# A change to a kernel

A Trainium2 kernel in raw Bass. Each change is traced through the code before it is run; then its result is given, and at the end why.

## The inputs

From the reference program:

~~~python
D_MODEL = 2048
BATCH = 1
SEQ = 256
DEPTH = 2
MEM_LEN = 256
EPS = 1e-6
ROPE_THETA = 10000.0
POOL_WINDOWS = (2, 4, 8, 16)
POOL_GROUPS = len(POOL_WINDOWS)
POOL_GC = D_MODEL // POOL_GROUPS
N_HEADS = 16
HEAD_DIM = D_MODEL // N_HEADS
IDX_HEADS = 16
IDX_DIM = 64
TOPK_MAX = 256
Q_BLOCK = 128
X_HEADS = 4
X_HEAD_DIM = 128
FFN_HIDDEN = ((8 * D_MODEL + 3 * 256 - 1) // (3 * 256)) * 256
ATTN_SPLITS = (N_HEADS * HEAD_DIM, HEAD_DIM, HEAD_DIM, IDX_HEADS * IDX_DIM, IDX_DIM, IDX_HEADS)
ATTN_IN = sum(ATTN_SPLITS)
N_POOL_LAYERS = (DEPTH + 1) // 2
N_ATTN_LAYERS = DEPTH // 2
HEAD_DIM_2 = 64
HALF_DIM = HEAD_DIM_2 // 2
N_MIXERS = 4
N_HEADS_PER_MIXER = 8
MIX_WIDTH = N_MIXERS * N_HEADS_PER_MIXER * HEAD_DIM_2
IN_COLS = 4 * MIX_WIDTH + N_HEADS_PER_MIXER
N_QK_NORMED = 3
RMS_EPS = 1e-6
DILATED_SEGMENTS = ((128, 1), (512, 4), (2048, 16))
MOBA_BLOCK = 256
MOBA_TOPK = 3
MOBA_Q_CHUNK = 64
NEG = -1e30
SCALE = HEAD_DIM_2 ** -0.5
_drawn_inputs = setup_inputs
def setup_inputs(seed=0):
    out = dict(first_inputs(seed))
    for name, value in second_inputs(seed + 1).items():
        if name != "x":
            out[name + "_2"] = value
    return out
def setup_inputs(seed=0):
    import zlib
    import numpy as np
    out = dict(_drawn_inputs(seed))
    spreads = {}
    factors = {'norm_xattn': 7.207,
     'norm_memory': 5.672,
     'norm_gain_2': 4.979,
     'q_norm_gain_2': 8.0,
     'k_norm_gain_2': 8.0}
    for name, (base, spread) in spreads.items():
        noise = np.random.default_rng([zlib.crc32(name.encode()), seed]).standard_normal(out[name].shape)
        drawn = base * np.exp(spread * noise) if base else spread * noise
        out[name] = jnp.asarray(drawn.astype(out[name].dtype))
    for name, factor in factors.items():
        out[name] = (out[name] * factor).astype(out[name].dtype)
    return out
~~~

## The kernel

This version passes the check below. Parts that the changes do not touch are left out, as marked.

~~~python
import numpy as np
import concourse.bass as bass
from concourse import mybir
from concourse.alu_op_type import AluOpType as ALU
from contextlib import ExitStack
F32 = mybir.dt.float32
F32R = mybir.dt.float32r
I32 = mybir.dt.int32
ACT = mybir.ActivationFunctionType
AX = mybir.AxisListType
P = 128
SEQ = 256
TB = SEQ // P
D = 2048
KT = D // P
# ... lines 16 to 21 left out
CB = 512
UK = 2
NS = 4
THETA = 10000.0
# ... lines 26 to 29 left out
WINDOWS = (2, 4, 8, 16)
class Linear:
    def __init__(self, u0, wview, kts, pairs, cols, per_pair=2, width=CB):
        self.u0, self.w, self.kts, self.pairs, self.cols = u0, wview, kts, pairs, cols
        self.per_pair, self.width = per_pair, width
        self.units = len(kts[0]) // UK
        self.body = per_pair * self.units
        self.u1 = u0 + pairs * self.body
def program(nc, a):
    ctx = ExitStack()
    with ctx:
# ... lines 41 to 46 left out
        def at(name, shape, off, dt=F32):
            return nc.alloc_sbuf_tensor_at(name, [P] + list(shape), dt, offset=off)
        def new(name, shape, dt=F32):
            off = top[0]
            top[0] += (4 * int(np.prod(shape)) + 31) // 32 * 32
            assert top[0] <= base + slab_bytes, (name, top[0] - base - slab_bytes)
            return at(name, shape, off, dt)
        x = new("x", [TB, D])
        actT_hi = new("actT_hi", [KT, SEQ], F32R)
        actT_lo = new("actT_lo", [KT, SEQ], F32R)
        w_raw = new("w_raw", [NS, UK * CB])
        w_hi = new("w_hi", [NS, UK * CB], F32R)
        w_lo = new("w_lo", [NS, UK * CB], F32R)
        SG = top[0]
        sg = new("sg", [TB, CB])
        hid = new("hid", [TB, CB])
        U = top[0]
# ... lines 64 to 67 left out
        band = at("band", [4, 2, SEQ], U + 16384)
# ... lines 69 to 95 left out
        ident = new("ident", [P])
        causal = new("causal", [TB, SEQ])
        dilated = new("dilated", [TB, SEQ])
        tri = new("tri", [2 * P])
# ... lines 100 to 103 left out
        gcols = new("gcols", [len(GAINS), KT])
# ... lines 105 to 108 left out
        TABLES = top[0]
# ... lines 110 to 113 left out
        rr = new("rr", [96])
        rt = new("rt", [96])
        rmem = new("rmem", [TB])
        rx = new("rx", [TB])
        fing = new("fing", [KT])
        nmx = new("nmx", [3, 4])
# ... lines 120 to 133 stand in the diff
        turnA = at("turnA", [256], SG + 1024)
        turnB = at("turnB", [256], SG + 3072)
        ropeA = at("ropeA", [1024], U + 32768)
        ropeB = at("ropeB", [1024], U + 36864)
        kidup = at("kidup", [TB, P], SCR)
        ixr = at("ixr", [2, 4, SEQ], SCR + 2048)
# ... lines 140 to 142 left out
        ps = ctx.enter_context(nc.psum_tensor("ps", [P, 8, 512], F32))
        w_loaded = [sem(f"w_loaded{s}") for s in range(NS)]
        w_hi_done = sem("w_hi_done")
        w_lo_done = sem("w_lo_done")
        w_used = sem("w_used")
        acc_free = [sem("acc_even_free"), sem("acc_odd_free")]
        row0_used = sem("row0_used")
# ... lines 150 to 153 left out
        ident_in = sem("ident_in")
# ... lines 155 to 195 left out
        lf_done = sem("lf_done")
        cum_done = sem("cum_done")
        ncum_done = sem("ncum_done")
# ... lines 199 to 209 left out
        def add(name, wview, kts, pairs, cols, per_pair=2, width=CB):
# ... lines 211 to 253 left out
        def turns(eng, li, body, alone=0):
# ... lines 255 to 272 left out
        def load_linear(sp, name):
            li = L[name]
            def body(i):
                for b in range(li.per_pair):
                    c0 = li.cols(i)[b]
                    for j in range(li.units):
# ... lines 279 to 283 left out
                        if v >= NS:
                            sp.wait_ge(w_lo_done, v - NS + 1 + i * li.body)
# ... lines 286 to 290 left out
        def act_split(act, us, i=0, body=0, first=False):
# ... lines 292 to 294 left out
            act.wait_ge(w_loaded[v % NS], 16 * (v // NS + 1) + i * (16 * body // NS))
            if not first:
                act.wait_ge(w_used, us + 1 + i * body)
            nc.scalar.activation(w_hi[:, v % NS], w_raw[:, v % NS], ACT.Copy).then_inc(w_hi_done, 1)
        def dve_split(dve, us, i=0, body=0, first=False):
# ... lines 300 to 302 left out
            dve.wait_ge(w_hi_done, v + 1 + i * body)
            nc.vector.tensor_tensor(w_lo[:, v % NS], w_raw[:, v % NS], w_hi[:, v % NS].bitcast(F32),
                                    ALU.subtract).then_inc(w_lo_done, 1)
        def split_turns(eng, split, name, evac=None, mid=None, turn_x=None, unroll=False):
            li = L[name]
            who = "act" if split is act_split else "dve"
            def body(i):
                for b in range(li.per_pair):
                    for j in range(li.units):
                        us = li.u0 + b * li.units + j
                        last = evac and j == li.units - 1
                        if isinstance(i, int):
                            split(eng, us + i * li.body)
                        else:
                            split(eng, us, i, li.body)
# ... lines 318 to 320 left out
                        if last:
                            evac(i, b, li.u0 + (b + 1) * li.units + i * li.body)
                    if turn_x:
                        owed[who].append((1, lambda i=i, b=b: turn_x(i, b)))
            turns(eng, li, body, li.pairs if unroll or turn_x else 1 if owed[who] else 0)
        def pe_linear(pe, name, hi, lo, ready, ready0, k_off=0, mid=None, turned=None, unroll=False, rows=0):
            li = L[name]
            def body(i):
                for b in range(li.per_pair):
                    half = half_of(name, b)
                    h0 = half0[name][half] + sum(half_of(name, c) == half for c in range(b))
                    if h0 >= 1:
                        pe.wait_ge(acc_free[half], h0 + i * blocks_in(name, half))
# ... lines 334 to 354 stand in the diff
                        pay("pe", j)
# ... lines 356 to 368 stand in the diff
                        elif j == 0:
# ... lines 370 to 381 stand in the diff
            li = L[f"rest{l}"]
            for e in range(NREST):
                for j in range(li.units):
                    us = li.u0 + e * li.units + j
                    if j == li.units - 1:
                        func = ACT.Silu if REST[e] >= 12 else ACT.Copy
                        act.wait_ge(row0_used, NREST * l + e + 1)
                        nc.scalar.activation(pall[:, REST[e], 0], ps[:, 0], func, scale=rx[:, 0:1])\
                            .then_inc(row_free[0], 1)
                        act.wait_ge(w_used, us + 1)
                        nc.scalar.activation(pall[:, REST[e], 1], ps[:, 1], func, scale=rx[:, 1:2])\
                            .then_inc(row_free[1], 1)
                    act_split(act, us)
                    mid(8 * e + j)
        def dve_rest(dve, l, mid):
            li = L[f"rest{l}"]
            for t in range(li.body):
# ... lines 399 to 403 left out
        def alink(ins):
            act_n[0] += 1
            ins.then_inc(act_step, 1)
            nc.scalar.wait_ge(act_step, act_n[0])
        def amark(ins):
            act_n[0] += 1
            ins.then_inc(act_step, 1)
        def vmark(ins):
            dve_n[0] += 1
            ins.then_inc(dve_step, 1)
        def vlink(ins):
            dve_n[0] += 1
            ins.then_inc(dve_step, 1)
            nc.vector.wait_ge(dve_step, dve_n[0])
# ... lines 418 to 422 left out
        def act_norm_steps(act, name, src):
            n = NORMS.index(name)
            def squares(h):
# ... lines 426 to 434 left out
                nc.scalar.activation(junk[:, h], src[:, h], ACT.Square, accum_out=ss[:, h:h + 1]).then_inc(sq_done, 1)
# ... lines 436 to 450 left out
        def dve_norm_steps(dve, name):
            n = NORMS.index(name)
            def variance():
                dve.wait_ge(sq_done, TB * (n + 1))
                nc.vector.tensor_scalar(nv[:, 0:TB], ss[:, 0:TB], 1.0 / D, EPS, ALU.mult, ALU.add).then_inc(var_done, 1)
# ... lines 456 to 503 left out
        def pe_turn(pe, name, src, ready, count, pool=False, part=None):
# ... lines 505 to 508 left out
            for c in range(*(part or (chunks,))):
                if src is pall and c == 6:
                    pe.wait_ge(y_last, TSY[name])
                if t0 + c >= 4:
                    pe.wait_ge(t_lo_done, t0 + c - 3)
                for kk in range(2):
# ... lines 515 to 524 stand in the diff
                            tile = (pall[:, k // 4, h, (k % 4) * P:(k % 4 + 1) * P] if src is pall else
                                    src[:, h, k * P:(k + 1) * P])
                            mm = nc.tensor.transpose(ps[:, 4 + c % 4, o:o + P], tile, ident[:])
                mm.then_inc(t_done, 1)
        def act_turn(act, name, gain=None, hi=None, k_off=0, part=None):
            t0, chunks = TS[name]
            hi = actT_hi if hi is None else hi
            if gain:
                act.wait_ge(gcols_in, 16)
            for c in range(*(part or (chunks,))):
                act.wait_ge(t_done, t0 + c + 1)
                k = 2 * c + k_off
                if gain is None:
                    nc.scalar.activation(hi[:, k:k + 2], ps[:, 4 + c % 4].rearrange("p (k t) -> p k t", k=2),
                                         ACT.Copy).then_inc(t_hi_done, 1)
                    continue
                g = GAINS.index(gain)
                for kk in range(2):
                    ins = nc.scalar.activation(hi[:, k + kk], ps[:, 4 + c % 4, kk * SEQ:(kk + 1) * SEQ], ACT.Copy,
                                               scale=gcols[:, g, 2 * c + kk:2 * c + kk + 1])
                ins.then_inc(t_hi_done, 1)
        def dve_turn(dve, name, gain=None, hi=None, lo=None, k_off=0, part=None):
            t0, chunks = TS[name]
            hi, lo = (actT_hi, actT_lo) if hi is None else (hi, lo)
            for c in range(*(part or (chunks,))):
                dve.wait_ge(t_hi_done, t0 + c + 1)
                k = 2 * c + k_off
                if gain is None:
                    nc.vector.tensor_tensor(lo[:, k:k + 2], ps[:, 4 + c % 4].rearrange("p (k t) -> p k t", k=2),
                                            hi[:, k:k + 2].bitcast(F32), ALU.subtract).then_inc(t_lo_done, 1)
                    continue
                g = GAINS.index(gain)
                for kk in range(2):
                    ins = nc.vector.scalar_tensor_tensor(
# ... lines 559 to 561 left out
                ins.then_inc(t_lo_done, 1)
        def block_no(name, i, b):
            return b if name == "pool" else 2 * i + b
        def pe_turn_x(pe, name, turned, i, b):
# ... lines 566 to 574 left out
            for c in range(2):
                for kk in range(2):
                    for h in range(TB):
                        o = kk * SEQ + h * P
                        k = 2 * c + kk
                        mm = nc.tensor.transpose(ps[:, 4 + 2 * p + c, o:o + P], stg[p][:, h, k * P:(k + 1) * P], ident[:])
                mm.then_inc(t_done, 1)
# ... lines 582 to 585 left out
        def act_turn_x(act, name, turned, i, b):
            t0 = TS[turned][0]
            e = block_no(name, i, b)
            for c in range(2):
                act.wait_ge(t_done, t0 + 2 * e + c + 1)
                for kk in range(2):
                    k = 2 * c + kk
                    ins = nc.scalar.activation(actT_hi[:, bass.ds(4 * e + k, 1)].rearrange("p o t -> p (o t)"),
                                               ps[:, 4 + 2 * (b % 2) + c, kk * SEQ:(kk + 1) * SEQ], ACT.Copy,
                                               scale=gain_of(turned, e, k))
                ins.then_inc(t_hi_done, 1)
        def dve_turn_x(dve, name, turned, i, b):
            t0 = TS[turned][0]
            e = block_no(name, i, b)
            for c in range(2):
                dve.wait_ge(t_hi_done, t0 + 2 * e + c + 1)
                for kk in range(2):
                    k = 2 * c + kk
                    ins = nc.vector.scalar_tensor_tensor(
# ... lines 605 to 608 left out
                ins.then_inc(t_lo_done, 1)
        def ready_of(name):
            return lambda b, j: TS[name][0] + (2 * b if name == "mix0" else 0) + j + 1
        def acc(half, w=CB):
            return ps[:, 2 * half:2 * half + 2, 0:w]
        def act_copy_out(act, name, dst, scale, rstd_at, last=True, mid=None, func=ACT.Copy, unroll=False):
            li = L[name]
            def evac(i, b, used):
# ... lines 617 to 619 left out
                for tb in range(TB):
                    ins = nc.scalar.activation(out[:, tb], ps[:, 2 * half_of(name, b) + tb, 0:li.width], func,
                                               scale=scale[:, tb:tb + 1])
                ins.then_inc(acc_free[half_of(name, b)], 1)
            split_turns(act, act_split, name, evac, mid, unroll=unroll)
            if last:
                for half in range(2):
                    n = half0[name][half] + li.pairs * blocks_in(name, half)
                    if n:
                        act.wait_ge(acc_free[half], n)
                act.sem_inc(proj_done, 1)
        def dve_add_out(dve, name, turned):
            li = L[name]
            pool = name == "pool"
            def evac(i, b, used):
# ... lines 635 to 642 left out
                if pool:
                    sc = pscale[:, c0:c0 + CB].rearrange("p (o n) -> p o n", o=1).broadcast_to([P, TB, CB])
                    vlink(nc.vector.tensor_tensor(stg[b % 2][:], acc(b % 2), sc, ALU.mult))
                    nc.vector.tensor_tensor(stg[b % 2][:], xb, stg[b % 2][:], ALU.add).then_inc(stg_done, 1)
                else:
                    nc.vector.tensor_tensor(stg[b % 2][:], xb, acc(b % 2), ALU.add).then_inc(stg_done, 1)
# ... lines 649 to 653 left out
        def pool_copies(pool, name):
            li = L[name]
            def body(i):
                for b in range(li.per_pair):
# ... lines 658 to 660 left out
                    nc.gpsimd.tensor_copy(x[:, :, bass.ds(c0, CB)], stg[b % 2][:]).then_inc(x_copied, 1)
            turns(pool, li, body)
        def dve_last(dve, name):
            li = L[name]
            def evac(i, b, used):
                dve.wait_ge(w_used, used)
                xb = x[:, :, bass.ds(li.cols(i)[b], CB)]
                nc.vector.tensor_tensor(xb, xb, acc(b % 2), ALU.add).then_inc(acc_free[b % 2], 1)
            split_turns(dve, dve_split, name, evac)
        NH = HID // CB
        def turn_c(eng, l, body):
            body(0, True)
            with eng.Fori(1, NH) as i:
                body(i, False)
        AFTER_FFN = ("mix1", "final")
        def pe_ffn(pe, l):
            li = L[f"fin{l}"]
            h0 = NH * l
            def transposes(i):
                pe.wait_ge(hid_done, h0 + i)
                for j in range(4):
                    for h in range(TB):
                        mm = nc.tensor.transpose(ps[:, 4 + j // 2, (j % 2) * SEQ + h * P:(j % 2) * SEQ + (h + 1) * P],
                                                 hid[:, h, j * P:(j + 1) * P], ident[:])
                mm.then_inc(ht_done, 1)
            def body(i, first):
                for b in range(2):
# ... lines 688 to 691 left out
                            pe.wait_ge(silu_done, h0 + i)
                    else:
                        if first:
                            pe.wait_ge(acc_free[1], half0[f"fin{l}"][1])
                        else:
                            pe.wait_ge(hid_done, h0 + i)
# ... lines 698 to 714 stand in the diff
                        if b == 0 and first:
                            pay("pe", j)
            turn_c(pe, l, body)
            owed["pe"].append((2, lambda: transposes(NH)))
            pe.wait_ge(silu_done, h0 + NH)
            pe_linear(pe, f"fout{l}", hidT_hi, hidT_lo, ht_lo_done, lambda b, j: h0 + min(NH, j // 2 + 1),
                      turned=AFTER_FFN[l])
        def act_ffn(act, l):
            li = L[f"fin{l}"]
            h0 = NH * l
            def hi_part(i):
                act.wait_ge(ht_done, h0 + i)
                nc.scalar.activation(hidT_hi[:, bass.ds(4 * i - 4, 4)],
                                     ps[:, 4:6].rearrange("p b (j t) -> p (b j) t", j=2), ACT.Copy)\
                    .then_inc(ht_hi_done, 1)
            def body(i, first):
                for b in range(2):
                    for j in range(li.units):
                        act_split(act, li.u0 + b * li.units + j, i, li.body)
# ... lines 734 to 737 left out
                    if b == 0:
# ... lines 739 to 743 left out
                        for tb in range(TB):
                            ins = nc.scalar.activation(sg[:, tb], ps[:, tb], ACT.Silu, scale=rx[:, tb:tb + 1])
                        ins.then_inc(silu_done, 1)
# ... lines 747 to 749 left out
        def dve_ffn(dve, l):
# ... lines 751 to 758 left out
            def body(i, first):
# ... lines 760 to 767 left out
                dve.wait_ge(w_used, li.u0 + (i + 1) * li.body)
                if not (l == 0 and first):
                    dve.wait_ge(ht_done, h0 + i)
                for tb in range(TB):
                    ins = nc.vector.scalar_tensor_tensor(out=hid[:, tb], in0=ps[:, 2 + tb], scalar=rx[:, tb:tb + 1],
                                                         in1=sg[:, tb], op0=ALU.mult, op1=ALU.mult)
                ins.then_inc(hid_done, 1)
# ... lines 775 to 781 left out
        SLOT = (0, 2, 1, 3)
        def pe_job(pe, job, psum=0):
# ... lines 784 to 790 left out
            for t, (src, col) in enumerate(job["src"]):
                mm = nc.tensor.transpose(ps[:, psum + col // 512, col % 512:col % 512 + P], src, ident[:])
            mm.then_inc(qt_done, 1)
        def act_job(act, job, psum=0):
            act.wait_ge(qt_done, job["n"] + 1)
            w = job["width"]
            nc.scalar.activation(job["dst"], ps[:, psum:psum + 2].rearrange("p b n -> p (b n)")[:, 0:w]
                                 if w > 512 else ps[:, psum, 0:w], ACT.Copy).then_inc(qt_copied, 1)
        def pe_scores(pe, un):
            n, nk = un["n"], un["keys"]
            pe.wait_ge(qt_copied, un["jobs"])
            if n >= 1:
# ... lines 803 to 813 stand in the diff
        def dve_scores(dve, un):
            n, nk = un["n"], un["keys"]
            dve.wait_ge(sc_done, n + 1)
            if n >= 3:
                dve.wait_ge(pt_done, n - 2)
            out = S(n)[:, :, 0:nk]
            if un["mask"] is None:
                nc.vector.tensor_scalar(out, scores_ps(nk), un["scale"], None, ALU.mult).then_inc(sc_read, 1)
            else:
                m = un["mask"].rearrange("p (o n) -> p o n", o=1).broadcast_to([P, 4, nk])
                nc.vector.scalar_tensor_tensor(out=out, in0=scores_ps(nk), scalar=un["scale"], in1=m,
                                               op0=ALU.mult, op1=ALU.add).then_inc(sc_read, 1)
            dve.wait_ge(sc_read, n + 1)
            nc.vector.tensor_reduce(nmx[:, n % 3], out, AX.X, ALU.max, negate=True).then_inc(mx_done, 1)
        def act_exp(act, un):
            n, nk = un["n"], un["keys"]
            act.wait_ge(mx_done, n + 1)
            for h in range(4):
                s = SLOT[h]
                ins = nc.scalar.activation(S(n)[:, s, 0:nk], S(n)[:, s, 0:nk], ACT.Exp,
                                           bias=nmx[:, n % 3, s:s + 1], accum_out=sums[:, n % 4, h:h + 1])
            ins.then_inc(p_done, 1)
        def pe_probs(pe, un):
# ... lines 837 to 840 left out
            for h in range(4):
                for kb in range(nb):
                    t = h * nb + kb
                    mm = nc.tensor.transpose(ps[:, 4 + t // 4, (t % 4) * P:(t % 4 + 1) * P],
                                             S(n)[:, SLOT[h], kb * P:(kb + 1) * P], ident[:])
            mm.then_inc(pt_done, 1)
        def act_probs(act, un):
# ... lines 848 to 851 left out
            src = ps[:, 4:4 + nb]
            dst = PT[:, n % 2].rearrange("p a b n -> p (a b n)")[:, 0:nb * 512].rearrange("p (b n) -> p b n", b=nb)
            nc.scalar.activation(dst, src, ACT.Copy).then_inc(pt_copied, 1)
        def pe_values(pe, un):
# ... lines 856 to 860 left out
            for h in range(4):
                for kb in range(nb):
                    t = h * nb + kb
                    mm = nc.tensor.matmul(ps[:, 6 + n % 2, h * hd:(h + 1) * hd], pt[:, t * P:(t + 1) * P],
                                          un["v"](h, kb), start=(kb == 0), stop=(kb == nb - 1))
            mm.then_inc(pv_done, 1)
        def dve_out(dve, un):
# ... lines 868 to 872 left out
            nc.vector.tensor_tensor(un["out"], o, r, ALU.mult).then_inc(o_done, 1)
# ... lines 874 to 887 left out
        def act_attend(act, units, extra=None):
# ... lines 889 to 901 left out
        def dve_attend(dve, units, extra=None):
# ... lines 903 to 939 left out
        def dsa_units():
            out = []
            for g in range(4):
# ... lines 943 to 945 left out
                for tb in range(TB):
                    nk = (tb + 1) * P
# ... lines 948 to 954 left out
        SCORED = (10, 14, 18, 22, 26, 30, 34, 38, 68, 72, 76, 80)
        def pair_job(m, g):
            src = []
            for r in range(2):
                for pr in range(2):
                    c = g * 256 + pr * P
                    for h in range(TB):
                        src.append((proj(r, m)[:, h, c:c + P], (2 * r + pr) * SEQ + h * P))
            job = new_job(src, None, 1024)
# ... lines 964 to 966 left out
        def head_ops(buf, which, h, lo, hi):
            return qkT[(h % 2) * 64:(h % 2) * 64 + 64, buf, 2 * which + h // 2, lo:hi]
        def mixer_units(l):
            out = []
            for t, (m, mask) in enumerate(((0, dilated), (2, causal), (3, causal))):
                if m == 3:
                    stages[f"s{l}"] = [pair_job(1, g) for g in range(2)]
                for g in range(2):
                    job = pair_job(m, g)
                    job["nat"] = (normed, 3 * l + 3) if m == 3 else (m_turned, 2 * l + t + 1)
                    for tb in range(TB):
                        nk = (tb + 1) * P
# ... lines 979 to 985 stand in the diff
                                        k=[head_ops(job["buf"], 1, h, 0, nk) for h in range(4)],
                                        mask=mask[:, tb, 0:nk], scale=0.125,
                                        v=lambda h, kb, m=m, c0=c0: proj(2, m)[:, kb, c0 + h * 64:c0 + (h + 1) * 64],
                                        out=proj(0, m)[:, tb, c0:c0 + 256].rearrange("p (h d) -> p h d", h=4)))
                        UN[0] += 1
# ... lines 991 to 1003 left out
        def pe_stick_z(pe, l, q):
# ... lines 1005 to 1010 left out
            for hh in range(2):
# ... lines 1012 to 1014 left out
                mm = nc.tensor.matmul(ps[:, 4 + p + hh, 256:384], head_ops(buf, 1, h, P, SEQ),
                                      head_ops(buf, 0, h, P, SEQ), start=True, stop=True)
            mm.then_inc(st_z, 1)
        def pe_stick_r(pe, l, q):
# ... lines 1019 to 1022 left out
            for hh in range(2):
                nc.tensor.matmul(ps[:, 2 + hh, 0:256], low[:], W[:, hh, 0:256], start=True, stop=False)
                nc.tensor.matmul(ps[:, 2 + hh, 128:256], tri[:, P:2 * P], W[:, hh, 256:384], start=False, stop=True)
                mm = nc.tensor.matmul(ps[:, 2 + hh, 256:384], low[:], W[:, hh, 256:384], start=True, stop=True)
            mm.then_inc(st_r, 1)
        def pe_stick_v(pe, l, q):
            g, p, Z, W, c0 = piece(q)
            pe.wait_ge(st_a, 4 * l + q + 1)
            for hh in range(2):
# ... lines 1032 to 1035 left out
                mm = nc.tensor.matmul(o1, Z[:, hh, 256:384], v[1], start=False, stop=True)
            mm.then_inc(st_o, 1)
# ... lines 1038 to 1051 left out
        def dve_stick(dve, l, pos_):
# ... lines 1053 to 1060 left out
            def softplus(q):
                g, p, Z, W, _ = piece(q)
                dve.wait_ge(st_ln, 4 * l + q + 1)
                nc.vector.scalar_tensor_tensor(out=W, in0=Z, scalar=0.0, in1=W, op0=ALU.max,
                                               op1=ALU.add).then_inc(st_sp, 1)
            def weights(q):
                g, p, Z, W, _ = piece(q)
                dve.wait_ge(st_r, 4 * l + q + 1)
                nc.vector.tensor_tensor(Z, Z, ps[:, 2:4, 0:384], ALU.subtract).then_inc(st_d, 1)
# ... lines 1070 to 1097 left out
        def pe_mixers(pe, l, pos_):
            units = stages[f"m{l}"]
            if pos_ == SCORED[0] - 2:
                pe.wait_ge(proj_done, PROJ[f"qk{l}"])
                pe.wait_ge(ncum_done, l + 1)
# ... lines 1103 to 1116 left out
            if pos_ - 4 in SCORED:
                un = units[SCORED.index(pos_ - 4)]
                pe.wait_ge(row_free[1], un["vals"])
# ... lines 1120 to 1164 left out
        wf_hi_done = sem("wf_hi_done")
        wf_lo_done = sem("wf_lo_done")
        f_done = sem("f_done")
        f_copied = sem("f_copied")
# ... lines 1169 to 1235 left out
        def pe_index(pe, pos_):
# ... lines 1237 to 1240 left out
            if 12 <= pos_ < 20:
# ... lines 1242 to 1255 left out
                mm.then_inc(ix_done, 1)
# ... lines 1257 to 1268 left out
        def dve_index(dve, pos_):
# ... lines 1270 to 1282 left out
            ins.then_inc(ix_added, 1)
            dve.wait_ge(ix_added, t + 1)
        def dsa_select(dve):
            for tb in range(TB):
# ... lines 1287 to 1289 left out
                for q in range(TOPK // 8):
                    src = sc if q == 0 else isw[:, 0:nk]
# ... lines 1292 to 1297 left out
        def pool_queries(pool):
            pool.wait_ge(nat_done, 1)
            for half in range(2):
                pool.wait_ge(proj_done, PROJ[f"aq{half}"])
# ... lines 1302 to 1317 left out
        def heads_sum(dve, l, t, r, tmp):
# ... lines 1319 to 1321 left out
            if r == 1:
                b = slice(32 * t, 32 * t + 32)
                nc.vector.tensor_scalar(nv[:, b], ss[:, b], 1.0 / 64, EPS, ALU.mult, ALU.add).then_inc(hvar_done, 1)
# ... lines 1325 to 1360 left out
        def pool_heads(pool, l):
            for t, m in enumerate((0, 2)):
# ... lines 1363 to 1367 left out
                pool.sem_inc(m_turned, 1)
        hvar_done = sem("hvar_done")
        hsqrt_done = sem("hsqrt_done")
        def forget_parts(act, dve, l):
            if act:
# ... lines 1373 to 1400 stand in the diff
                act.wait_ge(fx_done, l + 1)
                alink(nc.scalar.activation(fl[:], fl[:], ACT.Exp))
                nc.scalar.activation(fl[:], fl[:], ACT.Ln, bias=1.0).then_inc(fl_done, 1)
# ... lines 1404 to 1425 stand in the diff
        CONSTS = [("inv", inv[:]), ("pos", pos[:]), ("band", band[:]), ("pscale", pscale[:]), ("causal", causal[:]), ("dilated", dilated[:]), ("tri", tri[:]), ("low", low[:]),
                  ("strictT", strictT[:]), ("cs2", cs2[:]), ("hgain", hgain[:]), ("fbias", fbias[:])]
        N_CONST = len(CONSTS) - 2
        block = ctx.enter_context(nc.Block())
        YT = KT + 12
        kv_dram = nc.dram_tensor("kv1_kept", (P, TB, 1024), F32, kind="Internal").ap()
        @block.sync
        def _(sp):
# ... lines 1434 to 1437 left out
            for b in range(4):
                sp.wait_ge(acc_free[b % 2], h_[b % 2] + b // 2 + 1)
                sp.dma_start(out_rows[:, :, b * CB:(b + 1) * CB], x[:, :, b * CB:(b + 1) * CB]).then_inc(x_out, 16)
            sp.wait_ge(x_out, 64)
        @block.gpsimd
        def _(pool):
            pool.dma_start(ident[:], a["c_ident"]).then_inc(ident_in, 16)
            pool.dma_start(gcols[:], a["c_gcols"]).then_inc(gcols_in, 16)
            x_rows = a["x"].rearrange("o (h p) d -> p (o h) d", p=P)
            for n, (name, dst) in enumerate(CONSTS):
# ... lines 1448 to 1450 left out
                if n == 2:
                    for b in range(4):
                        pool.wait_ge(w_used, 2 * b + 1)
                        pool.dma_start(x[:, :, b * CB:(b + 1) * CB], x_rows[:, :, b * CB:(b + 1) * CB]).then_inc(x_in, 16)
                pool.wait_ge(w_used, 8 + 2 * (n - 2))
                pool.dma_start(dst, a["c_" + name]).then_inc(consts_in, 16)
            for half in range(2):
                pool.wait_ge(acc_free[half], half0["pool"][half])
# ... lines 1459 to 1468 left out
            pool.dma_start(wf[:], a["c_wf"][:, 0]).then_inc(wf_in, 16)
# ... lines 1470 to 1474 left out
            pool.dma_start(wf[:], a["c_wf"][:, 1]).then_inc(wf_in, 16)
# ... lines 1476 to 1481 left out
        def _(pe):
            pe.wait_ge(ident_in, 16)
            pe_turn(pe, "mem", mem_s, mem_in[0], 16, part=(0, 2))
            for m in range(1, 4):
                owed["pe"].append(((0, 1, 3)[m - 1], lambda m=m: pe_turn(pe, "mem", mem_s, mem_in[m], 16,
                                                                         part=(2 * m, 2 * m + 2))))
# ... lines 1488 to 1530 left out
        def _(act):
# ... lines 1532 to 1572 left out
            for l in range(2):
# ... lines 1574 to 1580 left out
                act_copy_out(act, f"qk{l}", lambda i, b: pall[:, 2 * i + 4 * b], rx, RSTD[f"in{l}"], unroll=True,
# ... lines 1582 to 1588 left out
                owed["act"].append((1, lambda l=l: act_turn(act, f"y{l}", None, yT_hi, part=(6, 8))))
                if l == 0:
                    act_beside_add(act, "out0", "in1")
                else:
                    split_turns(act, act_split, "out1")
        @block.vector
        def _(dve):
            dve_split(dve, 0, first=True)
# ... lines 1597 to 1602 stand in the diff
            dve_turn(dve, "mem", "mem", part=(2, 4))
            dve_split(dve, 3, first=True)
            owed["dve"] += [(1, lambda: dve_turn(dve, "mem", "mem", part=(4, 6))),
                            (3, lambda: dve_turn(dve, "mem", "mem", part=(6, 8)))]
            owed["dve"] += dve_norm_steps(dve, "mem") + [(7, lambda: dve_angles(dve))]
            split_turns(dve, dve_split, "kv0")
# ... lines 1609 to 1644 left out
            owed["dve"] += [(t, lambda t=t: dve_turn(dve, "ay", None, hidT_hi, hidT_lo, YT,
                                                     part=(4 + 2 * t, 6 + 2 * t))) for t in range(2)]
# ... lines 1647 to 1694 left out
        width = np.minimum(t + 1, win)
# ... lines 1696 to 1702 left out
    row = np.concatenate([f(THETA) ** (-(np.arange(0, d, 2, dtype=f) / f(d))) for d in (128, 64)]).astype(f)
# ... lines 1704 to 1733 left out
~~~

## The check

Each version is built for the chip and then run in the instruction-level simulator with its race detector on. The run must end, and the outputs must be finite and agree with the reference within bounds. A version can fail by a data race, a semaphore race, a deadlock, NaN or inf, wrong values, a read of memory that it has not written, or a refusal by the build. The simulator fills memory that was never written with NaN and refuses most reads of bytes that still belong to an earlier tile. The race detector takes semaphore waits and drains, with what follows from them, as order. Queue order serves between TensorE's matmuls and transposes, except in the row-tile case below; on another engine it does not order a compute instruction's write after an earlier compute instruction's read, whatever the distance. It also counts as data races, when nothing orders them, two engines on one PSUM bank and 32-partition quadrant, reads included; two matmuls from different row tiles of one tiling mode into one bank and quadrant; and two Pool instructions in which different Q7 cores both read or both write the same 16 partitions, the cores being counted from each operand's start partition. A wait on an engine's compute instruction covers its earlier compute instructions. Most reads of SBUF or PSUM bytes last written under another tensor's name are refused, padding included.

## Change 1, to the kernel above

~~~diff
--- before.py
+++ after.py
@@ -120,14 +120,14 @@
         sums = new("sums", [4, 4])
         rsum = new("rsum", [2, 4])
         wf = at("wf", [KT * 8], TABLES)
-        wf_hi = at("wf_hi", [KT * 8], TABLES + KT * 8 * 4, F32R)
-        wf_lo = at("wf_lo", [KT * 8], TABLES + 2 * KT * 8 * 4, F32R)
+        wf_both = at("wf_both", [KT, 16], TABLES + KT * 8 * 4, F32R)
         fx = new("fx", [TB, 8])
         fl = new("fl", [TB, 8])
-        lf = new("lf", [TB, 8])
+        lf = at("lf", [TB, 104], SG + 4096)
+        sel = new("sel", [8], F32R)
         wis = at("wis", [TB, 16], SG + 1024)
         mx8 = new("mx8", [8])
-        ncum = at("ncum", [SEQ], SG)
+        ncum = at("ncum", [SEQ], SG, F32R)
         fT = at("fT", [SEQ], SG + 2048)
         ang = at("ang", [TB, 96], U + 61440)
         rnd = at("rnd", [TB, 96], U + 62464)
@@ -334,21 +334,28 @@
                     for j in range(li.units):
                         us = li.u0 + b * li.units + j
                         s = us % NS
-                        pe.wait_ge(w_lo_done, us + 1 + i * li.body)
+                        pe.wait_ge(w_hi_done, us + 1 + i * li.body)
                         if b == 0 or name == "pool":
                             pe.wait_ge(ready, ready0(b, j))
+                        ks = [li.kts[b][UK * j + kk] + (4 * b if name == "pool" else 0) + k_off for kk in range(UK)]
                         for kk in range(UK):
-                            k = li.kts[b][UK * j + kk] + (4 * b if name == "pool" else 0) + k_off
                             c = kk * li.width
                             for tb in range(TB):
                                 if rows and i == 0 and b == 0 and j == 0 and kk == 0:
                                     pe.wait_ge(row_free[tb], rows)
-                                for part, (lhs, rhs) in enumerate(((hi, w_hi), (hi, w_lo), (lo, w_hi))):
-                                    mm = nc.tensor.matmul(
-                                        ps[:, 2 * half + tb, 0:li.width], lhs[:, k, tb * P:(tb + 1) * P],
-                                        rhs[:, s, c:c + li.width],
-                                        start=(j == 0 and kk == 0 and part == 0),
-                                        stop=(j == li.units - 1 and kk == UK - 1 and part == 2))
+                                for part, lhs in enumerate((hi, lo)):
+                                    nc.tensor.matmul(
+                                        ps[:, 2 * half + tb, 0:li.width], lhs[:, ks[kk], tb * P:(tb + 1) * P],
+                                        w_hi[:, s, c:c + li.width],
+                                        start=(j == 0 and kk == 0 and part == 0), stop=False)
+                        pe.wait_ge(w_lo_done, us + 1 + i * li.body)
+                        for kk in range(UK):
+                            c = kk * li.width
+                            for tb in range(TB):
+                                mm = nc.tensor.matmul(
+                                    ps[:, 2 * half + tb, 0:li.width], hi[:, ks[kk], tb * P:(tb + 1) * P],
+                                    w_lo[:, s, c:c + li.width],
+                                    start=False, stop=(j == li.units - 1 and kk == UK - 1))
                         mm.then_inc(w_used, 1)
                         if mid:
                             mid(i, b, j)
@@ -356,13 +363,22 @@
                     if turned:
                         owed["pe"].append((1, lambda i=i, b=b: pe_turn_x(pe, name, turned, i, b)))
             turns(pe, li, body, li.pairs if turned or unroll else 1 if owed["pe"] or rows else 0)
+        def pe_rest_low(tb, j, s):
+            for kk in range(UK):
+                k = UK * j + kk
+                mm = nc.tensor.matmul(ps[:, tb], actT_hi[:, k, tb * P:(tb + 1) * P], w_lo[:, s, kk * CB:(kk + 1) * CB],
+                                      start=False, stop=(k == KT - 1))
+            return mm
         def pe_rest(pe, l, mid):
             li = L[f"rest{l}"]
             for e in range(NREST):
                 for j in range(li.units):
                     us = li.u0 + e * li.units + j
                     s = us % NS
-                    pe.wait_ge(w_lo_done, us + 1)
+                    whole = j < li.units - 1
+                    pe.wait_ge(w_hi_done, us + 1)
+                    if not whole:
+                        pe.wait_ge(w_lo_done, us + 1)
                     for tb in range(TB):
                         if j == 0 and e == 0:
                             pe.wait_ge(acc_free[0], half0[f"rest{l}"][0])
@@ -370,12 +386,18 @@
                             pe.wait_ge(row_free[tb], NREST * l + e)
                         for kk in range(UK):
                             k = UK * j + kk
-                            for part, (lhs, rhs) in enumerate(((actT_hi, w_hi), (actT_hi, w_lo), (actT_lo, w_hi))):
-                                mm = nc.tensor.matmul(ps[:, tb], lhs[:, k, tb * P:(tb + 1) * P],
-                                                      rhs[:, s, kk * CB:(kk + 1) * CB],
-                                                      start=(k == 0 and part == 0), stop=(k == KT - 1 and part == 2))
-                        if tb == 0 and j == li.units - 1:
-                            mm.then_inc(row0_used, 1)
+                            for part, lhs in enumerate((actT_hi, actT_lo)):
+                                nc.tensor.matmul(ps[:, tb], lhs[:, k, tb * P:(tb + 1) * P],
+                                                 w_hi[:, s, kk * CB:(kk + 1) * CB],
+                                                 start=(k == 0 and part == 0), stop=False)
+                        if not whole:
+                            mm = pe_rest_low(tb, j, s)
+                            if tb == 0:
+                                mm.then_inc(row0_used, 1)
+                    if whole:
+                        pe.wait_ge(w_lo_done, us + 1)
+                        for tb in range(TB):
+                            mm = pe_rest_low(tb, j, s)
                     mm.then_inc(w_used, 1)
                     mid(8 * e + j)
         def act_rest(act, l, mid):
@@ -515,10 +537,15 @@
                     k = 2 * c + kk
                     if pool:
                         g = k // 4
-                        nc.tensor.matmul(ps[:, 4 + c % 4, kk * SEQ:(kk + 1) * SEQ], src[:, 0, k * P:(k + 1) * P],
-                                         band[:, g, 0], start=True, stop=False)
-                        mm = nc.tensor.matmul(ps[:, 4 + c % 4, kk * SEQ:(kk + 1) * SEQ], src[:, 1, k * P:(k + 1) * P],
-                                              band[:, g, 1], start=False, stop=True)
+                        o = kk * SEQ
+                        out = ps[:, 4 + c % 4]
+                        w = P + WINDOWS[-1]
+                        nc.tensor.matmul(out[:, o + P:o + SEQ], src[:, 1, k * P:(k + 1) * P], band[:, g, 1, P:SEQ],
+                                         start=True, stop=False)
+                        nc.tensor.matmul(out[:, o + P:o + w], src[:, 0, k * P:(k + 1) * P], band[:, g, 0, P:w],
+                                         start=False, stop=True)
+                        mm = nc.tensor.matmul(out[:, o:o + P], src[:, 0, k * P:(k + 1) * P], band[:, g, 0, 0:P],
+                                              start=True, stop=True)
                     else:
                         for h in range(TB):
                             o = kk * SEQ + h * P
@@ -698,17 +725,23 @@
                     for j in range(li.units):
                         us = li.u0 + b * li.units + j
                         s = us % NS
-                        pe.wait_ge(w_lo_done, us + 1 + i * li.body)
+                        pe.wait_ge(w_hi_done, us + 1 + i * li.body)
                         if first and b == 0:
                             pe.wait_ge(t_lo_done, TS[f"ffn{l}"][0] + j + 1)
                         for kk in range(UK):
                             k = UK * j + kk
                             for tb in range(TB):
-                                for part, (lhs, rhs) in enumerate(((actT_hi, w_hi), (actT_hi, w_lo), (actT_lo, w_hi))):
-                                    mm = nc.tensor.matmul(
+                                for part, lhs in enumerate((actT_hi, actT_lo)):
+                                    nc.tensor.matmul(
                                         ps[:, 2 * b + tb], lhs[:, k, tb * P:(tb + 1) * P],
-                                        rhs[:, s, kk * CB:(kk + 1) * CB], start=(k == 0 and part == 0),
-                                        stop=(k == KT - 1 and part == 2))
+                                        w_hi[:, s, kk * CB:(kk + 1) * CB], start=(k == 0 and part == 0), stop=False)
+                        pe.wait_ge(w_lo_done, us + 1 + i * li.body)
+                        for kk in range(UK):
+                            k = UK * j + kk
+                            for tb in range(TB):
+                                mm = nc.tensor.matmul(
+                                    ps[:, 2 * b + tb], actT_hi[:, k, tb * P:(tb + 1) * P],
+                                    w_lo[:, s, kk * CB:(kk + 1) * CB], start=False, stop=(k == KT - 1))
                         mm.then_inc(w_used, 1)
                         if b == 0 and j == 2 and not first:
                             transposes(i)
@@ -803,11 +836,14 @@
                 pe.wait_ge(sc_read, n)
             for h in range(4):
                 o = ps[:, 2 + SLOT[h] // 2, (SLOT[h] % 2) * SEQ:(SLOT[h] % 2) * SEQ + nk]
-                mm = nc.tensor.matmul(o, un["q"][h], un["k"][h], start=True, stop=un["row"] is None)
                 if un["row"] is not None:
                     if h == 0:
                         pe.wait_ge(ncum_done, un["rown"])
-                    mm = nc.tensor.matmul(o, un["row"][h], ncum[0:8, 0:nk], start=False, stop=True)
+                    nc.tensor.matmul(o, un["row"][h], ncum[h % 2 * 64:h % 2 * 64 + 40, 0:nk], start=(h < 2), stop=False)
+            for h in range(4):
+                o = ps[:, 2 + SLOT[h] // 2, (SLOT[h] % 2) * SEQ:(SLOT[h] % 2) * SEQ + nk]
+                mm = nc.tensor.matmul(o, un["q"][h], un["k"][h], start=un["row"] is None,
+                                      stop=un["row"] is None or h >= 2)
             mm.then_inc(sc_done, 1)
         def scores_ps(nk):
             return ps[:, 2:4].rearrange("p b (h n) -> p (b h) n", h=2)[:, :, 0:nk]
@@ -979,7 +1015,8 @@
                         c0 = g * 256
                         row = None
                         if m == 3:
-                            row = [ident[0:8, 4 * g + h:4 * g + h + 1].broadcast_to([8, P]) for h in range(4)]
+                            row = [sel[h % 2 * 64:h % 2 * 64 + 40, 4 * g + h:4 * g + h + 1].broadcast_to([40, P])
+                                   for h in range(4)]
                         out.append(dict(n=UN[0], keys=nk, hd=64, jobs=job["n"] + 1, new=[job] if tb == 0 else [],
                                         row=row, vals=in_rest(l, 8 + m), rown=l + 1,
                                         q=[head_ops(job["buf"], 0, h, tb * P, (tb + 1) * P) for h in range(4)],
@@ -1373,28 +1410,30 @@
                 act.wait_ge(wf_in, 16 * (l + 1))
                 if l:
                     act.wait_ge(f_done, l)
-                nc.scalar.activation(wf_hi[:], wf[:], ACT.Copy).then_inc(wf_hi_done, 1)
+                nc.scalar.activation(wf_both[:, :, 0:8], wf[:].rearrange("p (k n) -> p k n", n=8), ACT.Copy)\
+                    .then_inc(wf_hi_done, 1)
             if dve:
                 dve.wait_ge(wf_hi_done, l + 1)
-                nc.vector.tensor_tensor(wf_lo[:], wf[:], wf_hi[:].bitcast(F32), ALU.subtract).then_inc(wf_lo_done, 1)
+                nc.vector.tensor_tensor(wf_both[:, :, 8:16], wf[:].rearrange("p (k n) -> p k n", n=8),
+                                        wf_both[:, :, 0:8].bitcast(F32), ALU.subtract).then_inc(wf_lo_done, 1)
         def pe_forget(pe, l, pos_):
             if pos_ == 1:
                 pe.wait_ge(wf_lo_done, l + 1)
                 for k in range(KT):
-                    for part, (lhs, rhs) in enumerate(((wf_hi, actT_hi), (wf_lo, actT_hi), (wf_hi, actT_lo))):
-                        mm = nc.tensor.matmul(ps[0:8, 4, 0:SEQ], lhs[:, k * 8:(k + 1) * 8], rhs[:, k],
-                                              start=(k == 0 and part == 0), stop=(k == KT - 1 and part == 2))
+                    nc.tensor.matmul(ps[0:16, 4, 0:SEQ], wf_both[:, k], actT_hi[:, k], start=(k == 0), stop=False)
+                    mm = nc.tensor.matmul(ps[0:8, 4, 0:SEQ], wf_both[:, k, 0:8], actT_lo[:, k], start=False,
+                                          stop=(k == KT - 1))
                 mm.then_inc(f_done, 1)
             if pos_ == 5:
                 pe.wait_ge(f_copied, l + 1)
                 for tb in range(TB):
-                    mm = nc.tensor.transpose(ps[:, 5, tb * 8:(tb + 1) * 8], fT[0:8, tb * P:(tb + 1) * P],
-                                             ident[0:8, 0:8])
+                    mm = nc.tensor.transpose(ps[:, 5, tb * 16:(tb + 1) * 16], fT[0:16, tb * P:(tb + 1) * P],
+                                             ident[0:16, 0:16])
                 mm.then_inc(f_turned, 1)
             if pos_ == 13:
                 pe.wait_ge(lf_done, l + 1)
-                nc.tensor.matmul(ps[0:8, 6, 0:SEQ], lf[:, 0], tri[:], start=True, stop=False)
-                nc.tensor.matmul(ps[0:8, 6, P:SEQ], lf[:, 1], tri[:, 0:P], start=False, stop=True)\
+                nc.tensor.matmul(ps[0:104, 6, 0:SEQ], lf[:, 0], tri[:], start=True, stop=False)
+                nc.tensor.matmul(ps[0:104, 6, P:SEQ], lf[:, 1], tri[:, 0:P], start=False, stop=True)\
                     .then_inc(cum_done, 1)
         def act_forget(act, l, pos_):
             if pos_ == 9:
@@ -1404,22 +1443,33 @@
         def dve_forget(dve, l, pos_):
             if pos_ == 3:
                 dve.wait_ge(f_done, l + 1)
-                nc.vector.tensor_copy(fT[0:8, :], ps[0:8, 4, 0:SEQ]).then_inc(f_copied, 1)
+                nc.vector.tensor_copy(fT[0:16, :], ps[0:16, 4, 0:SEQ]).then_inc(f_copied, 1)
+                vlink(nc.vector.memset(lf[:], 0.0))
             if pos_ == 7:
                 dve.wait_ge(f_turned, l + 1)
                 for tb in range(TB):
-                    vlink(nc.vector.scalar_tensor_tensor(out=fx[:, tb], in0=ps[:, 5, tb * 8:(tb + 1) * 8],
+                    vlink(nc.vector.scalar_tensor_tensor(out=fx[:, tb], in0=ps[:, 5, tb * 16:tb * 16 + 8],
                                                          scalar=rx[:, tb:tb + 1], in1=fbias[:, l, tb],
+                                                         op0=ALU.mult, op1=ALU.add))
+                    vlink(nc.vector.scalar_tensor_tensor(out=fx[:, tb], in0=ps[:, 5, tb * 16 + 8:tb * 16 + 16],
+                                                         scalar=rx[:, tb:tb + 1], in1=fx[:, tb],
                                                          op0=ALU.mult, op1=ALU.add))
                 nc.vector.scalar_tensor_tensor(out=fl[:], in0=fx[:], scalar=-1.0, in1=fx[:], op0=ALU.mult,
                                                op1=ALU.min).then_inc(fx_done, 1)
             if pos_ == 11:
                 dve.wait_ge(fl_done, l + 1)
-                nc.vector.scalar_tensor_tensor(out=lf[:], in0=fx[:], scalar=0.0, in1=fl[:], op0=ALU.min,
-                                               op1=ALU.subtract).then_inc(lf_done, 1)
+                for c in range(0, 104, 32):
+                    ins = nc.vector.scalar_tensor_tensor(out=lf[:, :, c:c + 8], in0=fx[:], scalar=0.0, in1=fl[:],
+                                                         op0=ALU.min, op1=ALU.subtract)
+                ins.then_inc(lf_done, 1)
             if pos_ == 15:
                 dve.wait_ge(cum_done, l + 1)
-                nc.vector.tensor_scalar(ncum[0:8, :], ps[0:8, 6, 0:SEQ], -8.0, None, ALU.mult).then_inc(ncum_done, 1)
+                vlink(nc.vector.tensor_scalar(ncum[0:104, :], ps[0:104, 6, 0:SEQ], -8.0, None, ALU.mult))
+                for r in (32, 96):
+                    ins = nc.vector.scalar_tensor_tensor(out=ncum[r:r + 8, :], in0=ps[r:r + 8, 6, 0:SEQ], scalar=-8.0,
+                                                         in1=ncum[r:r + 8, :].bitcast(F32), op0=ALU.mult,
+                                                         op1=ALU.subtract)
+                ins.then_inc(ncum_done, 1)
         PROJ = {}
         for n_ in ("xq0", "akv_end", "aq0", "aq1", "xq1", "qk0", "qk1"):
             PROJ[n_] = len(PROJ) + 1
@@ -1597,6 +1647,10 @@
             dve.wait_ge(gcols_in, 16)
             nc.vector.tensor_tensor(fing[:], gcols[:, GAINS.index("final")], gcols[:, GAINS.index("in0")], ALU.mult)\
                 .then_inc(fing_done, 1)
+            dve.wait_ge(ident_in, 16)
+            vlink(nc.vector.tensor_copy(sel[0:104], ident[0:104, 104:112]))
+            for r in range(0, 104, 32):
+                vmark(nc.vector.tensor_copy(sel[r:r + 8], ident[r:r + 8, r:r + 8]))
             dve_turn(dve, "mem", "mem", part=(0, 2))
             dve_split(dve, 1, first=True)
             dve_split(dve, 2, first=True)
~~~

### Trace

1. Hunks in order.
- Allocation: `wf_hi`/`wf_lo` become `wf_both` [16,16] F32R; `lf` grows to [2,104] and moves to SG+4096; `sel` [8] F32R is new; `ncum` becomes F32R.
- `pe_linear`, `pe_rest`, `pe_ffn`: the w_hi products wait on `w_hi_done`, the w_lo products come last after `w_lo_done`. Banks 0-3.
- `pe_turn` pool: the band matmuls are cut to nonzero columns. Banks 4-7.
- `pe_scores`: row terms go first, K=40 at partition 0 or 64, then q·k. Banks 2, 3.
- Mixer `row`: built from `sel`.
- Forget gate: 16 rows in bank 4, 16-column transposes in bank 5, 104 rows in bank 6, `ncum` as hi and lo rows.
- DVE prologue: fills `sel`.

2. Space and overlap. `wf_both` starts at TABLES+512 and takes 16*16*4 = 1024 bytes, exactly the two old 512-byte pieces. `sel` adds 32 bytes while the old `lf` gave up 64. `sg` is 2*512*4 = 4096 bytes from SG, so `lf` covers the first 832 bytes of `hid`. `ncum` (SG..+1024), `wis`/`turnA` (+1024..+2048), `fT` (+2048..+3072) and `turnB` (+3072..+4096) miss it. Whether another tensor lies over `hid` is in omitted lines.

3. `pe_linear` weight slots. Can PE read w_hi slot s too early or ACT overwrite it too soon? For us=5, s=1, PE waits `w_hi_done` >= 6, and ACT increments once per slot in order. ACT refills only after `act.wait_ge(w_used, us + 1 + i * body)`, and `w_used` sits on the last low matmul, later than every read of both halves. DVE refills w_lo after the new `w_hi_done`, hence after the same `w_used`. PE still passes `w_lo_done` before signalling, so DVE's read of w_hi is also ahead of ACT's overwrite.

4. Flags in `pe_linear`. j=0, kk=0, part=0 starts each bank (tb selects bank 2*half+tb); everything else accumulates; the final w_lo product stops. The three products per k are all present: hi·w_hi, lo·w_hi, hi·w_lo. `ks[kk]` keeps the old formula.

5. Did the early wait on `w_lo_done` also order PSUM against DVE reads? A later hi matmul now waits only for ACT at that point. Banks reused within a linear have `acc_free[half]`; a first use passes `pe.wait_ge(ready, ...)` at b=0, and `ready` is used as the low-half count from DVE, covering earlier DVE instructions. `pe_ffn` has `silu_done`, `hid_done` and `acc_free[1]`; its branch for b=0 first is partly left out.

6. `pe_rest`, first trip e=0, j=0: hi products for tb 0 and 1, then `w_lo_done`, then low products for both; the last mm increments `w_used`. Last trip j=7: `whole` is false, both waits come first, tb=0 finishes with k=15 stop and gives `row0_used`, tb=1's mm gives `w_used`. One increment on each instruction. ACT waits `row0_used` before splitting unit us+4; PE at us needs only unit us, already split, so there is no cycle.

7. `pe_ffn`: `k == 0 and part == 0` starts, and the low product with k=15 stops. `transposes(i)` keeps its place after `w_used`, with the unchanged `hid_done` wait.

8. Pool bands. For kk=0: columns 128-255 start from src block 1, columns 128-143 add block 0, then columns 0-127 start from block 0. The Trainium skill's PSUM page says a `first_mm` matmul clears bits across the whole bank but not data; the accumulation into 128-143 is already issued, so the third start is harmless. The largest window is 16: outputs from 143 on need inputs from 128 at the earliest, and `width = np.minimum(t + 1, win)` shows a causal window. The dropped products are zeros.

9. Scores. SLOT=(0,2,1,3): h=0 and h=2 go to bank 2, h=1 and h=3 to bank 3. Row operands start at partition h%2*64, as `head_ops` does. So row group 0 writes only bank 2 and row group 64 only bank 3: no two row tiles share a bank. Starts on h=0 and h=1 clear each bank; h=2 and h=3 find clear bits on their columns and overwrite; the q·k matmuls then add. With `row` None, each q·k starts and stops as before.

10. Contents of `sel`. `ident[0:104, 104:112]` is all zero off the diagonal, then rows 0-7, 32-39, 64-71, 96-103 become 8x8 identities. Rows 0:40 hence sum row g and row 32+g; rows 64:104 sum 64+g and 96+g. The zero fill is ordered before the identities by `vlink`. PE reads after `ncum_done`, which covers earlier DVE work. The column index 4g+h is at most 7.

11. `wf_both` and bank 4. ACT fills columns 0:8, DVE 8:16 after `wf_hi_done`; PE waits `wf_lo_done`. The M=16 matmul at k=0 starts, then M=8 with actT_lo adds onto rows 0-7 of the same columns, whose bits are set. Rows 8-15 hold wf_lo·actT_hi, carried by `fT[0:16]`. Only the M=8 product stops; the PSUM page says `last_mm` has no effect.

12. Transposes and `fx`: tb*16 columns, 0:8 then 8:16, the second accumulating into `fx` after a `vlink`. One PSUM input per instruction. The sum is the old three products.

13. `lf`: zeroed at position 3, linked, then blocks at c=0,32,64,96 (last ends at 104) at position 11; `lf_done` on the last covers the rest. Every byte PE reads is written under `lf`. Is the memset ordered after old readers of `hid`? For l=1 the feed-forward transposes on PE precede the `f_done` increment that DVE waits just before. A GpSimd or ACT tensor placed over `hid` is not visible; the lines giving, for example, `stg` are left out.

14. `ncum`. M=104 puts the cumulative sums at rows 0-7, 32-39, 64-71, 96-103 and zeros elsewhere, so no stale rows enter K=40. The first op writes rounded -8·cum to all 104 rows; rows 32 and 96 become the residual, in place, after `vlink`. Starts at 0, 32 and 96 are quadrant boundaries, and both inputs share the quadrant. Bank 6 now spans four quadrants; `pe.wait_ge(ncum_done, l + 1)` stands before the first score unit, and bank users span all partitions anyway.

15. Types: `sel` and `ncum` are both F32R, each written as F32R by DVE, so the row matmul is uniform; hi plus lo keeps precision.

16. Weighing. No printed line gives a fault. The riskiest new access is the `lf` memset inside `hid`; the printed closure is `dve.wait_ge(f_done, l + 1)`, which covers PE; whether it also covers an unseen GpSimd reader, the printed lines do not show. The row-tile arrangement, next riskiest, is closed by SLOT matching h%2 to a bank. A pass is forecast, with a race over `hid` the main remaining possibility.

Verdict before the run: it passes the check (chance of passing: 78 in 100).

### Result

The version passed the check. It also gave the right result on a Trainium2 chip.

## Why change 1 passed

A near version failed with a data race:

~~~text
PsumBankConflict: PSUM bank conflict (core 0): PE WRITE(ps) and the earlier PE WRITE(ps) both use PSUM bank 3, partitions 0-31, and nothing orders them: the earlier instruction is PE instruction #10576 and engine PE is only synchronized with PE instructions through #10548. PSUM collision: two Tensor Engine matmuls from different row tiles (stationary operands at SBUF partitions 0 and 64, tiling mode 64x128) write the same PSUM bank quadrant (partitions 0-127 and 0-127) without ordering. The PE array runs different row tiles of one tiling mode concurrently; on trn2 this is NRT error 1004 (PSUM_COLLISION) at 4 or more fp32 columns per matmul and silently wrong sums at 1-2 columns.
[cut]
~~~

From that version to this one (the hunks that bear on the fault; 5 others are left out):

~~~diff
--- before.py
+++ after.py
@@ -840,5 +840,5 @@
                     if h == 0:
                         pe.wait_ge(ncum_done, un["rown"])
-                    nc.tensor.matmul(o, un["row"][h], ncum[0:40, 0:nk], start=(h < 2), stop=False)
+                    nc.tensor.matmul(o, un["row"][h], ncum[h % 2 * 64:h % 2 * 64 + 40, 0:nk], start=(h < 2), stop=False)
             for h in range(4):
                 o = ps[:, 2 + SLOT[h] // 2, (SLOT[h] % 2) * SEQ:(SLOT[h] % 2) * SEQ + nk]
@@ -1016,5 +1016,6 @@
                         row = None
                         if m == 3:
-                            row = [sel[0:40, 4 * g + h:4 * g + h + 1].broadcast_to([40, P]) for h in range(4)]
+                            row = [sel[h % 2 * 64:h % 2 * 64 + 40, 4 * g + h:4 * g + h + 1].broadcast_to([40, P])
+                                   for h in range(4)]
                         out.append(dict(n=UN[0], keys=nk, hd=64, jobs=job["n"] + 1, new=[job] if tb == 0 else [],
                                         row=row, vals=in_rest(l, 8 + m), rown=l + 1,
~~~

The likeliest breaking point is bank sharing in `pe_scores`. The new row term contracts over 40 partitions, so by the message's mode 64x128 it is a row tile like the q·k matmuls. The rule is in the PSUM page and the message: row tiles of one tiling mode run concurrently and may not write one bank and quadrant unordered, and queue order does not help there.

`SLOT = (0, 2, 1, 3)` sends h=0 and h=2 to bank 2, h=1 and h=3 to bank 3. `head_ops` starts q and k at `(h % 2) * 64`. The kept line reads `ncum[h % 2 * 64:h % 2 * 64 + 40, 0:nk]`, with `sel` sliced alike, so bank 2 meets only start 0 and bank 3 only start 64.

The near version used `ncum[0:40, 0:nk]` and `sel[0:40, ...]` for every head. In bank 3, row terms at 0 then met q·k at 64: the message's bank and both its starts. The exact pair is likely a row term and a q·k of an odd head.

The kernel before the change also had rows at 0 beside q·k at 64. Its 8-row operand likely ran in another tiling mode (no run isolates this).

The trace in hindsight. The forecast was right. Step 9 decided it, matching h%2 to one bank and one row start; the near version's message confirms that reason.

Step 10 is false in "sum row g and row 32+g": the column is `4 * g + h`, so rows 4g+h and 32+4g+h are summed (64+4g+h and 96+4g+h for the upper tile). The same step's "at most 7" is right.

Steps 2, 3, 5, 6 and 13 rest partly on left-out lines: the tensors over `hid`, the slot index, the readiness semaphores. The pass settles step 13's doubt, a race over `hid`, for the simulator; the chip run shows only a right result.

To carry over. When a matmul's contraction grows so that it may share a tiling mode with others, list each matmul's operand start partition against its PSUM bank, and check that no bank and quadrant gets two row tiles unordered.
